# A change to a kernel

A Trainium2 kernel in raw Bass. Each change is traced through the code before it is run; then its result is given, and at the end why.

## The inputs

From the reference program:

~~~python
D_MODEL = 1024
BATCH = 1
SEQ = 256
DEPTH = 1
DEC_BATCH = 8
DEC_SEQ = 1
PAST_LEN = 256
PAGE_SIZE = 128
H_A = 4
DK_A = 128
DV_A = 128
W_A = H_A * DV_A
HGRN_CHUNK = 64
H_B = 4
DK_B = 64
DV_B = 2 * DK_B
QK_B = H_B * 2 * DK_B
W_B = H_B * DV_B
Q_BLOCK = 128
NEG_INF = -1e30
N_EXPERTS = 32
TOP_K = 4
D_FF = D_MODEL
SWIGLU_LIMIT = 7.0
SWIGLU_ALPHA = 1.702
MOE_BLOCK = 128
EPS = 1e-6
IN_SPLITS = (W_A, 2 * W_A, 3 * W_A, 4 * W_A, 4 * W_A + QK_B, 4 * W_A + 2 * QK_B,
             4 * W_A + 2 * QK_B + W_B, 4 * W_A + 2 * QK_B + W_B + D_MODEL)
D_IN = 4 * W_A + 2 * QK_B + W_B + 2 * D_MODEL
kernel_name = 'hgrn2_diffattn_moe_decoder_step'
~~~

The reference program's inputs, by name, type and shape:

~~~text
x_prompt: float32 [1, 256, 1024]
x_sample: float32 [8, 1, 1024]
cache_k: float32 [1, 20, 128, 4, 128]
cache_v: float32 [1, 20, 128, 4, 128]
state_hgrn: float32 [1, 8, 4, 128, 128]
page_table: int32 [8, 2]
c_prompt: float32 [1, 1024]
c_sample: float32 [8, 1024]
w_mod: float32 [1, 1024, 6144]
b_mod: float32 [1, 6144]
g_pre_mix: float32 [1, 1024]
g_post_mix: float32 [1, 1024]
g_pre_ffn: float32 [1, 1024]
g_post_ffn: float32 [1, 1024]
w_in: float32 [1, 1024, 5632]
hgrn_lb: float32 [2, 512]
g_hgrn: float32 [1, 4, 128]
lam_q1: float32 [1, 64]
lam_k1: float32 [1, 64]
lam_q2: float32 [1, 64]
lam_k2: float32 [1, 64]
g_subln: float32 [1, 128]
w_proj_a: float32 [1, 512, 1024]
w_proj_b: float32 [1, 512, 1024]
w_out: float32 [1, 1024, 1024]
w_router: float32 [1, 1024, 32]
b_router: float32 [1, 32]
w_gate_up: float32 [1, 32, 1024, 2048]
b_gate_up: float32 [1, 32, 2048]
w_down: float32 [1, 32, 1024, 1024]
b_down: float32 [1, 32, 1024]
~~~

## The kernel

This version passes the check below. Parts that the changes do not touch are left out, as marked.

~~~python
import math
from contextlib import ExitStack
import numpy as np
import concourse.bass as bass
from concourse import mybir
F32 = mybir.dt.float32
BF16 = mybir.dt.bfloat16
I32 = mybir.dt.int32
U32 = mybir.dt.uint32
ALU = mybir.AluOpType
ACT = mybir.ActivationFunctionType
AX = mybir.AxisListType.X
P = 128
D = 1024
KC = D // P
TP = 256
NS = 8
T = TP + NS
NCH = 3
# ... lines 20 to 23 left out
NHC = TP // CHUNK
# ... lines 25 to 27 left out
E = 32
TOPK = 4
M = 32
MAXB = E + T * TOPK // M + 1
# ... lines 32 to 38 left out
UNIT = 4096
# ... lines 40 to 53 left out
def constants():
    c = np.zeros((P, NCONST), np.float32)
    def put(name, a):
        at, w = CONST[name]
# ... lines 58 to 67 left out
    for h in range(H):
        for lo, q0, n in ((0, 0, 128), (128, 128, 256)):
            dist = (q0 + p)[:, None] - np.arange(n)[None, :]
            bias[:, h, lo:lo + n] = np.where(dist >= 0, -slopes[h] * dist, NEG)
    put("bias", bias.reshape(P, -1))
    put("scan", np.tile((np.arange(T) % CHUNK != 0) & (np.arange(T) < TP), (P, 1)))
# ... lines 74 to 93 left out
for _i, _u in enumerate(IN_ORDER):
# ... lines 95 to 100 left out
UNIT_AT = {u: n for n, u in enumerate(UNITS)}
# ... lines 102 to 108 left out
AUX = {n: i for i, n in enumerate(AUX_ORDER)}
PROJ_ORDER = [n for u in IN_ORDER for n in IN_NAMES[u]]
PROJ = {n: i for i, n in enumerate(PROJ_ORDER)}
NPROJ = len(PROJ_ORDER)
def build(nc, a, o):
    ctx = ExitStack()
    with ctx:
# ... lines 116 to 118 left out
        def S(name):
            if name not in sems:
                sems[name] = ctx.enter_context(nc.semaphore(name))
            return sems[name]
# ... lines 123 to 126 left out
        at = 12 * SLOT
# ... lines 128 to 160 left out
        tab = sb("tab", [1, E + 2], I32)
# ... lines 162 to 166 left out
        PB = [ctx.enter_context(nc.psum_tensor(f"PB{i}", [P, 512], F32)) for i in range(8)]
        def C(name, rows=P):
            at, w = CONST[name]
            return cst[0:rows, at:at + w]
# ... lines 171 to 180 left out
        at = base + 4096 + H * T
# ... lines 182 to 236 left out
        at = 0
        for n, w in (("ssq", 3), ("rs", 3), ("lb", 12), ("omlb", 4), ("lam", 8), ("egl", 16), ("nm", 16),
                     ("l", 16), ("r", 16), ("snm", 1), ("sl", 1), ("sr", 1), ("top", 24), ("idx", 24),
                     ("idf", 24), ("ge", 12), ("gs", 3), ("gr", 3), ("g", 12), ("grel", 12),
                     ("nb", 32), ("incl", 32), ("cmp", 32), ("first", NCH), ("y2", 6), ("vaT", 32), ("vbT", 32),
# ... lines 242 to 245 left out
        def sv(n, lo=0, hi=None, rows=P, r0=0):
            s, w = sm[n]
            return small[r0:rows, s + lo:s + (w if hi is None else hi)]
        mo = {}
# ... lines 250 to 255 left out
        mo["y_part"] = cst[:, CONST["scan"][0] - 64:CONST["scan"][0] + 448]
        mo["eq"] = attf[:, 0:NCH * TOPK * M]
        mo["Pm"] = attf[:, 384:384 + NCH * M]
        mo["PgT"] = attf[:, 480:480 + T]
# ... lines 260 to 279 left out
        x1r = big[:, 3 * UNIT:3 * UNIT + NCH * D].rearrange("p (c d) -> p c d", c=NCH)
        g2r = big[:, 4 * UNIT:4 * UNIT + 2 * D].rearrange("p (s d) -> p s d", s=2)
        outr = big[:, 5 * UNIT:5 * UNIT + NCH * D].rearrange("p (c d) -> p c d", c=NCH)
        out_sq = big[:, 2 * UNIT:2 * UNIT + 512]
        acc_of = {(0, 0): PB[0], (0, 1): PB[1], (1, 0): PB[2], (1, 1): PB[3]}
        GU = PB[4]
        DN, MISC, ACC2 = (PB[5 + ((AUX["pos"] + 1) + i) % 3] for i in range(3))
        def acc(c, half):
            return acc_of[c, half][:, :]
# ... lines 289 to 317 left out
        def _(sp):
# ... lines 319 to 339 left out
            for n, u in enumerate(UNITS):
# ... lines 341 to 348 left out
                elif u[0] == "sc":
                    src = wmod[:, 2 * u[1]:2 * u[1] + 2, D:2 * D]
                    dst = dst.rearrange("p (k n) -> p k n", k=2)
                elif u[0] == "in":
                    src = win[:, :, u[1] * 512 + u[2] * 256:u[1] * 512 + (u[2] + 1) * 256]
                    dst = dst.rearrange("p (k n) -> p k n", k=KC)
                elif u[0] == "pb":
# ... lines 356 to 365 left out
                if u == ("wo", 1):
# ... lines 367 to 369 left out
                    sp.wait_ge(S("out_stored"), 32)
# ... lines 371 to 376 left out
            for n in range(1, 4):
                load_unit(n)
            sp.wait_ge(S("merge_free"), 2 * KC)
            load_unit(7)
            sp.wait_ge(S("wo_half_used"), 1)
            load_unit(4)
            sp.wait_ge(S("yo_full"), 4)
            load_unit(5)
            sp.wait_ge(S("x_spilled"), 32)
            sp.wait_ge(S("x1_half"), 2 * NCH)
            sp.wait_ge(S("aux_full"), AUX["xa1"] + 1)
            load_unit(6)
            sp.wait_ge(S("aux_full"), AUX["rt1"] + 1)
            load_unit(9)
            sp.wait_ge(S("tab_ready"), 1)
            for n in range(NSLOT, NLOAD):
                e, u = (n - NSLOT) // NU, (n - NSLOT) % NU
                if n == NSLOT or u == 0:
                    before = sp.value_load(used_tab[0:1, e:e + 1], min_val=0, max_val=NU * MAXB)
                sp.wait_ge(S("w_used"), before + (u + 1))
                if n < NLOAD - 1:
                    load_unit(n)
                else:
                    src = a["w_down"][0, E - 1, 4 * P:8 * P, :].rearrange("(p r) n -> p (r n)", r=4)
                    for i, (r0, r1) in enumerate(LAST_ROWS):
                        cols = slice(r0 * D, r1 * D)
                        sp.dma_start(unit_slot(n)[:, cols], src[:, cols]).then_inc(S(f"piece{i}_landed"), 16)
            before = sp.value_load(used_tab[0:1, E - 2:E - 1], min_val=0, max_val=NU * MAXB)
            sp.wait_ge(S("w_used"), before + NU)
            sp.dma_start(x1r[:, 0:2, :], x_spill[0:TP, :].rearrange("(c p) d -> p c d", p=P)).then_inc(S("x1_back"), 16)
            sp.dma_start(g2r[:, 0, :], bass.AP(g_rows.tensor, 9 * D, [[0, P], [1, D]])).then_inc(S("g2_loaded"), 16)
            for j in range(4):
# ... lines 409 to 415 stand in the diff
            sp.wait_ge(S("samples_stored"), 64)
        @block.gpsimd
        def _(pool):
            pool.dma_start(pgt[0:1, :], a["page_table"].rearrange("(a b) n -> a (b n)", a=1)).then_inc(S("pg_loaded"), 16)
            pool.dma_start(mod[0:4, 0, :].rearrange("j (s n) -> j s n", s=2),
                           bass.AP(a["b_mod"].tensor, 0, [[256, 4], [D, 2], [1, 256]])).then_inc(S("bmod_loaded"), 16)
            pool.memset(mod[:, 1:3, :], 0.0).then_inc(S("zeroed"), 1)
            pool.wait_ge(S("hT_ready"), KC)
            pool.wait_ge(S("sh1_landed"), 32)
            pool.wait_ge(S("zeroed"), 1)
            for j in range(4):
                src = bass.AP(a["b_mod"].tensor, 2048 + j * 512, [[0, 9], [2048, 2], [1, 512]])
                pool.dma_start(mod[32 * j:32 * j + 9, 1:3, :], src).then_inc(S("bmod_loaded"), 16)
            for i, n in enumerate(("lam_q1", "lam_k1", "lam_q2", "lam_k2")):
                pool.dma_start(lamv[:, i, :], bass.AP(a[n].tensor, 0, [[0, P], [1, 64]])).then_inc(S("lam_loaded"), 16)
            pool.dma_start(bias_f[:, 0:2 * D], a["b_gate_up"][0]).then_inc(S("bias_loaded"), 16)
            for j in range(4):
                g = a["g_post_mix"] if j < 2 else a["g_post_ffn"]
                src = bass.AP(g.tensor, (j % 2) * 512, [[0, 32], [1, 512]])
                pool.dma_start(gpost[32 * j:32 * j + 32, :], src).then_inc(S("gpost_loaded"), 16)
            for j in range(2):
                src = bass.AP(a["g_pre_ffn"].tensor, j * 512, [[0, 32], [1, 512]])
                pool.dma_start(gpre[32 * j:32 * j + 32, :], src).then_inc(S("gpost_loaded"), 16)
            pool.dma_start(wr[:, :, :], a["w_router"][0].rearrange("(k p) e -> p k e", p=P)).then_inc(S("wr_loaded"), 16)
            pool.dma_start(br[:, :], bass.AP(a["b_router"].tensor, 0, [[0, P], [1, E]])).then_inc(S("wr_loaded"), 16)
            st_in = a["state_hgrn"][0].rearrange("b h k v -> h k b v")
            st_out = o[7][0].rearrange("b h k v -> h k b v")
            pool.wait_ge(S("pg_loaded"), 16)
            def pages(b, dst, cache, sem):
                for g in range(NPG):
                    page = pool.value_load(pgt[0:1, b * NPG + g:b * NPG + g + 1], min_val=0,
                                           max_val=a["cache_k"].shape[1] - 1)
# ... lines 448 to 480 left out
            for which, (g, first) in enumerate(((1, 0), (2, 2), (1, 2), (2, 0))):
# ... lines 482 to 491 left out
            for which, parts in ((3, ffn_scale_s), (2, ffn_shift_s)):
                for lo, hi, dst in parts:
                    pool.dma_start(dst, g_rows[which, 1:9, lo:hi]).then_inc(S("ffn_loaded"), 16)
            for which, parts in ((2, ffn_shift), (3, ffn_scale)):
                for lo, hi, dst in parts:
                    pool.dma_start(dst, bass.AP(g_rows.tensor, which * 9 * D + lo, [[0, P], [1, hi - lo]])
                                   ).then_inc(S("ffn_loaded"), 16)
            pool.wait_ge(S("x1_ready"), 1)
            pool.dma_start(x_spill[TP:T, :], x[0:NS, 2, :]).then_inc(S("x_spilled"), 16)
# ... lines 501 to 503 left out
            pool.dma_start(x_spill[P:TP, :], x1_last).then_inc(S("last_spilled"), 16)
# ... lines 505 to 507 left out
            for lo, hi, row in ffn_shift:
                pool.tensor_tensor(xn[:, 1, lo:hi], xn[:, 1, lo:hi], row, ALU.add).then_inc(S("h2_ready"), 1)
# ... lines 510 to 512 left out
            for j in range(4):
                for half in range(2):
                    pool.dma_start(b_down[half][32 * j:32 * j + 32, :], a["b_down"][0, :, half * 512:(half + 1) * 512]
                                   ).then_inc(S("bdown_loaded"), 16)
        @block.tensor
        def _(pe):
# ... lines 519 to 532 left out
            def first_mods(bank, i, kind):
                if i == 0:
                    pe.wait_ge(S("bmod_loaded"), 16)
                    pe.wait_ge(S("cT_ready"), 1)
                    for j in range(4):
                        pe.matmul(bank[32 * j:32 * j + 32, 0:256], ident[0:4, j:j + 1].to_broadcast([4, 32]),
                                  mod[0:4, 0, kind * 256:(kind + 1) * 256], start=True, stop=False,
                                  tile_position=(0, 32 * j))
# ... lines 541 to 562 left out
            def first_unit_shift():
                bank = begin("r4")
                pe.wait_ge(S("SH1p_ready"), 1)
                for half in range(2):
                    w = unit("in", FIRST, half)
                    for k in range(KC):
                        j = k % 4
                        mm = pe.matmul(bank[32 * j:32 * j + 32, half * 256:(half + 1) * 256], SH1p[:, k, :],
# ... lines 571 to 588 left out
            def mods_after(u, half):
                for _ in range(MODS_AFTER[2 * IN_ORDER.index(u) + half]):
# ... lines 591 to 602 left out
            def in_T(u, *between):
                for j, name in enumerate(IN_NAMES[u]):
# ... lines 605 to 621 left out
            def in_tok(u, *between):
                names = IN_NAMES[u]
                banks = [proj_bank(n) for n in names]
                for half in range(2):
                    w = unit("in", u, half)
                    for c in range(2):
                        for k in range(KC):
                            mm = pe.matmul(banks[c][:, half * 256:(half + 1) * 256], hT[:, k, c * P:(c + 1) * P],
                                           w[:, k * 256:(k + 1) * 256], start=(k == 0), stop=(k == KC - 1))
                        if half:
                            mm.then_inc(S("proj_full"), 1)
                        for step in between[3 * half + c]:
                            step[0](*step[1:])
                    for k in range(KC):
                        j = k % 4
                        mm = pe.matmul(banks[2][32 * j:32 * j + 32, half * 256:(half + 1) * 256], hT[:, k, T - 32:T],
                                       w[:, k * 256:(k + 1) * 256], start=(k < 4), stop=(k >= 4))
                    mm.then_inc(S("proj_full" if half else "tok_half"), 1)
                    mods_after(u, half)
                    for step in between[3 * half + 2]:
# ... lines 642 to 684 left out
            def rows_from(name, src, cols, n):
# ... lines 686 to 689 left out
                for h in range(H):
                    mm = tr(bank[0:n, h * P:(h + 1) * P], src[:, h, cols])
# ... lines 692 to 697 left out
            def sample_rows(name):
                bank = begin(name)
                pe.wait_ge(S("proj_free" if name == "vas" else "kk_ready"), PROJ["vas"] + 1 if name == "vas" else 1)
                for h in range(H):
                    out = bank[32 * h:32 * h + NS, 0:P]
                    if name == "vas":
                        mm = pe.matmul(out, C("selt"), tok[:, h * P:(h + 1) * P], start=True, stop=True,
                                       tile_position=(0, 32 * h))
                    else:
                        mm = pe.matmul(out, KK[:, h, TP:T], ident, start=True, stop=True, tile_position=(0, 32 * h))
# ... lines 708 to 714 left out
            def outer(pair, b):
# ... lines 716 to 718 left out
                for i in range(2):
                    r = 32 * (2 * pair + i)
                    full(pe.matmul(banks[i][:, :], tok[r:r + NS, 0:P], vm[r:r + NS, 4 * b:4 * b + 4, :],
                                   start=True, stop=True, tile_position=(r, 0)))
# ... lines 723 to 815 left out
            in_tok(6, [(rows_from, "qs", QT, slice(TP, T), NS)],
                   [(rows_from, "tok0", KT_, slice(0, P), P)],
                   [(rows_from, "tok1", KT_, slice(P, 2 * P), P)],
                   [(rows_from, "toks", KT_, slice(TP, T), NS)],
# ... lines 820 to 866 left out
            def out_rows(c, i, lo=0, hi=KC):
                for s in range(lo, hi):
# ... lines 869 to 872 left out
            def x1_T(c, first, *names):
                n = rows_of[c]
                for i, name in enumerate(names):
# ... lines 876 to 910 left out
            for c in range(2):
                for half in range(2):
                    zero(acc(c, half), 512)
# ... lines 914 to 923 left out
            mm.then_inc(S("totals_full"), 1)
            def down_biases():
                pe.wait_ge(S("bdown_loaded"), 16 * 8)
                pe.wait_ge(S("gate_T_ready"), 1)
                for c in range(2):
                    for half in range(2):
                        for j in range(4):
                            rows = slice(32 * j, 32 * j + 32)
                            pe.matmul(acc(c, half)[rows, :], gate_T[rows, c * E:(c + 1) * E], b_down[half][rows, :],
                                      start=False, stop=False, tile_position=(32 * j, 32 * j))
                for j in range(4):
                    rows = slice(32 * j, 32 * j + 32)
                    pe.matmul(ACC2[rows, 0:256], gate_T[rows, 2 * E:3 * E],
                              b_down[j // 2][rows, (j % 2) * 256:(j % 2 + 1) * 256],
                              start=False, stop=False, tile_position=(32 * j, 32 * j))
# ... lines 939 to 947 left out
            def scatter_prompt(last, chunks=(0, 1)):
                for c in chunks:
                    for half in range(2):
                        rows = slice(64 * half + 32 * c, 64 * half + 32 * c + 32)
                        mm = pe.matmul(acc(c, half), mo["PgT"][rows, c * P:(c + 1) * P], mo["y"][rows, :],
                                       start=False, stop=last, tile_position=(64 * half + 32 * c, 0))
                return mm
            def scatter_samples(last):
                for j in range(4):
                    rows = slice(32 * j, 32 * j + 32)
                    mm = pe.matmul(ACC2[32 * j:32 * j + NS, 0:256], mo["PgT"][rows, TP:T],
                                   mo["y"][rows, (j % 2) * 256:(j % 2 + 1) * 256], start=False, stop=last,
                                   tile_position=(32 * j, 32 * j))
                mm.then_inc(S("scattered"), 1)
            def gates_T():
                for c in range(NCH):
                    n = rows_of[c]
                    for j in range(4):
                        mm = pe.matmul(GU[32 * j:32 * j + 32, c * P:c * P + n], mo["Pg"][0:n, c * M:(c + 1) * M],
                                       ident[0:n, 0:n], start=True, stop=True, tile_position=(0, 32 * j))
# ... lines 968 to 983 left out
            def rest(e, b):
# ... lines 985 to 994 left out
                    for u in range(2):
# ... lines 996 to 999 left out
                        for r in range(4):
                            if in_pieces:
                                for i, (r0, _r1) in enumerate(LAST_ROWS):
                                    if r == r0:
                                        pe.wait_ge(S(f"piece{i}_landed"), 16 * (len(UNITS[i::4]) + 1))
                            for half in range(2):
                                j = 2 * half + r % 2
                                mm = pe.matmul(DN[32 * j:32 * j + 32, :], mo["actT"][:, (4 * u + r) * M:(4 * u + r + 1) * M],
                                               w[:, r * D + half * 512:r * D + (half + 1) * 512],
                                               start=(u == 0 and r < 2), stop=(u == 1 and r >= 2))
                        mm.then_inc(S("w_used"), 1)
            pe.wait_ge(S("P_ready"), 1)
            pe.wait_ge(S("h2_ready"), NCH + 2)
            gather()
            pe.wait_ge(S("aux_free"), AUX["rt1"] + 1)
            zero(ACC2, 256)
            pe.wait_ge(S("sel_ready"), 1)
            pe.wait_ge(S("totals_read"), 1)
            blocks_of_first = pe.alloc_register("blocks_of_first")
            pe.reg_mov(blocks_of_first, 1)
            for e in range(E):
                if e == 2:
                    down_biases()
                if e == 0:
                    with pe.Fori(0, blocks_of_first) as b:
                        gate_up(e, b)
                        pe.wait_ge(S("tab_ready"), 1)
                        pe.reg_load(blocks_of_first, tab[0:1, 1:2])
                        rest(e, b)
                    continue
                first = pe.value_load(tab[0:1, e:e + 1], min_val=0, max_val=MAXB)
                last = pe.value_load(tab[0:1, e + 1:e + 2], min_val=1, max_val=MAXB)
                with pe.Fori(first, last) as b:
                    gate_up(e, b)
                    rest(e, b)
            nblocks = pe.value_load(tab[0:1, E:E + 1], min_val=1, max_val=MAXB)
# ... lines 1036 to 1054 stand in the diff
        @block.scalar
        def _(act):
            chain = {}
            def do(ins, sem="act_link"):
                chain[sem] = chain.get(sem, 0) + 1
                ins.then_inc(S(sem), 1)
                act.wait_ge(S(sem), chain[sem])
            for dst, src in ((vrows[VG1:VG1 + 8, :], a["g_pre_mix"].rearrange("a (k p) -> (a k) p", p=P)),
                             (vrows[VG2:VG2 + 8, :], a["g_pre_ffn"].rearrange("a (k p) -> (a k) p", p=P)),
                             (vrows[VLB:VLB + 8, :], a["hgrn_lb"].rearrange("a (k p) -> (a k) p", p=P)),
                             (vrows[VGA:VGA + 4, :], a["g_hgrn"][0]),
                             (vrows[VGB:VGB + 1, :], a["g_subln"])):
                act.dma_start(dst, src).then_inc(S("small_loaded"), 16)
            act.dma_start(x[0:NS, 2, :], a["x_sample"][:, 0, :]).then_inc(S("x_loaded"), 16)
            act.wait_ge(S("vt_ready"), 1)
            do(act.activation(VTs[:, 0:72], VT[:, 0:72], ACT.Sigmoid), "csig_ready")
            act.wait_ge(S("ssq_zero"), 1)
            do(act.activation(sv("sl"), eps[:, :], ACT.Sqrt))
            act.wait_ge(S("x_loaded"), 32)
            for c in (0, 2):
                n = rows_of[c]
                do(act.activation(hTf[0:n, 0:D], x[0:n, c, :], ACT.Square,
                                  accum_out=sv("ssq", c, c + 1, n)))
            act.wait_ge(S("ssq_zero"), 2)
            do(act.activation(sv("rs"), sv("ssq"), ACT.Sqrt, scale=1.0 / D, bias=eps[:, :]), "rms_ready")
            act.wait_ge(S("xn_ready"), 1)
            do(act.activation(xn[0:NS, 2, :], x[0:NS, 2, :], ACT.Copy, scale=sv("rs", 2, 3, NS)), "xn_ready")
            for k in range(KC):
                act.wait_ge(S("aux_full"), AUX[f"xt{k}"] + 1)
                act.wait_ge(S("aux_free"), AUX[f"xt{k}"])
                do(act.activation(hT[:, k, :], aux(f"xt{k}")[:, 0:T], ACT.Copy))
                act.nop().then_inc(S("aux_free"), 1)
# ... lines 1087 to 1094 left out
            def prompt_exp(h, m):
                i = 2 * h + m
                act.wait_ge(S("s_ready"), i + 1)
                for q, (lo, hi) in enumerate(((0, P), (P, 3 * P))):
                    c = 2 * i + q
                    s = att[h % 2][:, m, lo:hi]
                    do(act.activation(s, s, ACT.Exp, bias=sv("nm", c, c + 1), accum_out=sv("l", c, c + 1)), "p_ready")
# ... lines 1102 to 1117 left out
            act.dma_start(o[3][0, 0].rearrange("(c p) h n -> p c (h n)", p=P), vb[:, :, :]).then_inc(S("out_stored"), 16)
# ... lines 1119 to 1127 left out
            act.dma_start(o[6][0, :, 0].rearrange("b h n -> b (h n)"), vbs[:, :]).then_inc(S("out_stored"), 16)
# ... lines 1129 to 1132 left out
            for j, (h, m) in enumerate(((1, 0), (1, 1), (2, 0), (2, 1))):
# ... lines 1134 to 1146 left out
            do(act.activation(LN[:, :, 0:TP], LN[:, :, 0:TP], ACT.Exp))
            do(act.activation(sv("egl").rearrange("p (h c) -> p h c", h=H),
                              GC[:, :, CHUNK - 1:TP:CHUNK], ACT.Exp), "egl_ready")
# ... lines 1150 to 1152 left out
            do(act.activation(sP, sP, ACT.Exp, bias=sv("snm", rows=64), accum_out=sv("sl", rows=64)), "sp_ready")
# ... lines 1154 to 1157 left out
            for j in range(KC):
                if j == 3:
                    act.wait_ge(S("ob_ready"), 1)
                    do(act.activation(KDf, OBf, ACT.Square), "sqb_ready")
# ... lines 1162 to 1167 left out
            do(act.activation(ETf, OAf, ACT.Square), "sqa_ready")
# ... lines 1169 to 1175 left out
            def y_square(c, i):
# ... lines 1177 to 1183 left out
                do(act.activation(squares[0:n, :], src[0:n, :], ACT.Square,
                                  accum_out=sv("y2", 2 * c + i, 2 * c + i + 1, n)), "squares_ready")
# ... lines 1186 to 1188 left out
                                  aux(name)[:, :].rearrange("p (k t) -> p k t", k=4), ACT.Copy), f"x1T{c}_copied")
                act.nop().then_inc(S("aux_free"), 1)
            act.wait_ge(S("rows_stored"), 144)
            for step, c in enumerate(CHUNKS):
                n = rows_of[c]
                if c == 1:
                    act.wait_ge(S("aux_free"), AUX["xa0"])
                    for i in range(2):
                        x1T_copy(0, i, f"xa{i}")
                y_square(c, 0)
                y_square(c, 1)
                act.wait_ge(S("squares_summed"), 2 * step + 1)
                do(act.activation(sv("rs", c, c + 1, n), sv("rs", c, c + 1, n), ACT.Sqrt, scale=1.0 / D,
                                  bias=eps[0:n, :]), "roots_ready")
                for i in range(2):
                    act.wait_ge(S("x1_half"), 2 * step + i + 1)
                    cols = slice(i * 512, (i + 1) * 512)
                    do(act.activation(squares[0:n, :], x1_of(c)[0:n, cols], ACT.Square,
                                      accum_out=sv("s2", 2 * c + i, 2 * c + i + 1, n)), "squares_ready")
                if c == 1:
                    act.wait_ge(S("aux_free"), AUX["xb0"])
                    for i in range(2):
                        x1T_copy(1, i, f"xb{i}")
                act.wait_ge(S("squares_summed"), 2 * step + 2)
                do(act.activation(sv("rs2", c, c + 1, n), sv("rs2", c, c + 1, n), ACT.Sqrt, scale=1.0 / D,
                                  bias=eps[0:n, :]), "roots_ready")
            for step, c in enumerate(CHUNKS):
                n = rows_of[c]
                act.wait_ge(S("top_ready"), step + 1)
                do(act.activation(sv("ge", 4 * c, 4 * c + 4, n), sv("top", 8 * c, 8 * c + 4, n), ACT.Exp,
                                  bias=sv("gr", c, c + 1, n), accum_out=sv("gs", c, c + 1, n)), "ge_ready")
# ... lines 1220 to 1259 stand in the diff
            for h in range(2):
                act.wait_ge(S(f"s0_{h}_stored"), 32)
        @block.vector
        def _(dve):
            chain = {}
            def do(ins, sem="dve_link"):
                chain[sem] = chain.get(sem, 0) + 1
                ins.then_inc(S(sem), 1)
                dve.wait_ge(S(sem), chain[sem])
            def bank(name):
                dve.wait_ge(S("aux_full"), AUX[name] + 1)
                return aux(name)
            def ts(out, in_, s1, s2, op0, op1=None, sem="dve_link"):
                do(dve.tensor_scalar(out, in_, s1, s2, op0, op1) if op1 is not None
                   else dve.tensor_scalar(out, in_, s1, None, op0), sem)
            def tt(out, x0, x1, op, sem="dve_link"):
                do(dve.tensor_tensor(out, x0, x1, op), sem)
            def stt(out, x0, s, x1, op0, op1, sem="dve_link"):
                do(dve.scalar_tensor_tensor(out, x0, s, x1, op0, op1), sem)
            def copy(out, in_, sem="dve_link"):
                do(dve.tensor_copy(out, in_), sem)
            do(dve.memset(small[:, :], 0.0))
            do(dve.memset(eps[:, :], EPS), "ssq_zero")
            do(dve.memset(cT[:, :, :], 0.0))
            do(dve.memset(SH1p[:, :, :], 0.0))
            do(dve.memset(sv("g"), -1.0))
            copy(VT[:, 0:NV], bank("vt")[:, 0:NV])
            dve.nop().then_inc(S("aux_free"), 1)
            dve.nop().then_inc(S("vt_ready"), 1)
            l0, l1 = VT[:, VLB:VLB + 4], VT[:, VLB + 4:VLB + 8]
            tt(sv("lb", 0, 4), l0, l1, ALU.max)
# ... lines 1291 to 1300 left out
            do(dve.reciprocal(sv("rs"), sv("rs")), "xn_ready")
            for c in range(2):
                ts(xn[:, c, :], x[:, c, :], sv("rs", c, c + 1), None, ALU.mult)
            dve.nop().then_inc(S("xn_ready"), 1)
            def mod_rows(g):
# ... lines 1306 to 1312 left out
                else:
                    tt(mod[64:128, g, :], mod[64:128, g, :], gpost[64:128, :], ALU.mult)
                    stt(mod[0:64, g, :], mod[0:64, g, :], 1.0, gpre[:, :], ALU.add, ALU.mult)
                dve.nop().then_inc(S("mod_free"), 1)
            def scale_cols(A, b4, kind, gains):
                src = b4.rearrange("p (q j r) -> p j q r", q=4, j=4)[:, 2 * kind:2 * kind + 2, :, 0:9]
                for j in range(2):
                    g = VT[:, gains + 4 * j:gains + 4 * j + 4].unsqueeze(2).to_broadcast([P, 4, 9])
                    stt(A[:, 4 * j:4 * j + 4, :], src[:, j], 1.0, g, ALU.add, ALU.mult)
# ... lines 1322 to 1332 left out
            for q in range(2):
                g = VT[:, VG1 + q:VG1 + 8:2].unsqueeze(2).to_broadcast([P, 4, 9])
                stt(A1[:, q:KC:2, :], src[:, q], 1.0, g, ALU.add, ALU.mult)
            dve.wait_ge(S("aux_free"), AUX["mt0"])
            free()
            tt(hT[:, :, TP:T], hT[:, :, TP:T], A1[:, :, 1:9], ALU.mult)
            for k in range(KC):
                ts(hT[:, k, 0:TP], hT[:, k, 0:TP], A1[:, k, 0:1], None, ALU.mult, sem="hT_ready")
            dve.wait_ge(S("lbe_ready"), 1)
            tt(sv("lb", 0, 4), sv("lb", 4, 8), sv("lb", 8, 12), ALU.add)
            do(dve.reciprocal(sv("lb", 0, 4), sv("lb", 0, 4)))
# ... lines 1344 to 1354 left out
            tt(hT[:, :, TP:T], hT[:, :, TP:T], SH1[:, :, 1:9], ALU.add)
            for k in range(KC):
                ts(hT[:, k, 0:TP], hT[:, k, 0:TP], SH1[:, k, 0:1], None, ALU.add, sem="hT_ready")
# ... lines 1358 to 1362 left out
            for j in range(H):
                ts(QT[:, j, 0:TP], QT[:, j, 0:TP], b4_cols[:, j, 0:1], None, ALU.add)
            tt(QT[:, :, TP:T], QT[:, :, TP:T], b4_cols[:, :, 1:9], ALU.add, "q_shifted")
# ... lines 1366 to 1372 left out
            for i in range(2):
                cols = slice(i * D, (i + 1) * D)
                for part in range(3):
                    copy(biases[32 * part:32 * part + 32, cols], bias_f[:, cols])
                    if part < 2:
                        copy(bias_t, biases[32 * part:32 * part + 32, cols])
                        tt(bias_f[:, cols], bias_f[:, cols], bias_t, ALU.subtract)
            def rows_out(name, dst, ready=None):
                copy(dst, bank(name)[0:dst.shape[0], 0:dst.shape[1]])
                free()
                if ready:
                    dve.nop().then_inc(S(ready), 1)
# ... lines 1385 to 1391 left out
            def biased(h, m):
# ... lines 1393 to 1398 left out
                for q, (lo, hi) in enumerate(((0, P), (P, 3 * P))):
                    do(dve.tensor_reduce(sv("nm", 2 * i + q, 2 * i + q + 1), s[:, m, lo:hi], AX, ALU.max, negate=True))
                dve.nop().then_inc(S("s_ready"), 1)
            def difference(h):
                s = att[h % 2]
                dve.wait_ge(S("p_ready"), 4 * h + 4)
                do(dve.reciprocal(sv("r", 4 * h, 4 * h + 4), sv("l", 4 * h, 4 * h + 4)))
                ts(sv("r", 4 * h + 2, 4 * h + 4), sv("r", 4 * h + 2, 4 * h + 4), sv("lam", 4, 5), None, ALU.mult)
                for q, (lo, hi) in enumerate(((0, P), (P, 3 * P))):
                    r0, r1 = sv("r", 4 * h + q, 4 * h + q + 1), sv("r", 4 * h + 2 + q, 4 * h + 3 + q)
                    ts(s[:, 0, lo:hi], s[:, 0, lo:hi], r0, None, ALU.mult)
                    stt(pr(h)[:, lo:hi], s[:, 1, lo:hi], r1, s[:, 0, lo:hi], ALU.mult, ALU.add)
# ... lines 1411 to 1414 left out
            def out_b(h):
                copy(OB[:, h, 0:TP], bank(f"ob{h}")[:, 0:TP])
                free()
            def out_a(h):
                copy(OA[:, h, 0:TP], bank(f"oa{h}")[:, 0:TP])
# ... lines 1420 to 1460 left out
            for h in range(H):
                last = GC[:, h, CHUNK - 1:TP:CHUNK].unsqueeze(2).to_broadcast([P, NHC, CHUNK])
                tt(LN[:, h, 0:TP].rearrange("p (c t) -> p c t", c=NHC), last,
                   GC[:, h, 0:TP].rearrange("p (c t) -> p c t", c=NHC), ALU.subtract)
# ... lines 1465 to 1467 left out
            tt(AQ[:, :, 0:TP], AQ[:, :, 0:TP], ET[:, :, 0:TP], ALU.mult)
# ... lines 1469 to 1473 left out
            tt(self_prod, QT[:, :, TP:T].rearrange("p h b -> p b h"), KT_[:, :, TP:T].rearrange("p h b -> p b h"), ALU.mult)
# ... lines 1475 to 1480 left out
            do(dve.tensor_reduce(sv("snm", rows=64), sP, AX, ALU.max, negate=True))
            dve.nop().then_inc(S("ss_ready"), 1)
            dve.wait_ge(S("egl_ready"), 1)
            tt(LN[:, :, 0:TP], LN[:, :, 0:TP], KK[:, :, 0:TP], ALU.mult)
# ... lines 1485 to 1489 left out
            do(dve.reciprocal(sv("sr", rows=64), sv("sl", rows=64)))
            lamc = C("lamc", 64)
            stt(sv("coef", rows=64), lamc[:, 1:2], sv("lam", 4, 5, 64), lamc[:, 0:1], ALU.mult, ALU.add)
            tt(sv("sr", rows=64), sv("sr", rows=64), sv("coef", rows=64), ALU.mult)
            ts(sC, C("pair", 64), sv("sr", rows=64), None, ALU.mult)
# ... lines 1495 to 1509 left out
            def chunk_state(c):
                b = bank(f"kv{c}")
                for h in range(H):
# ... lines 1513 to 1515 left out
                    else:
                        i = h * NHC + c
                        stt(SA[:, c, h, :], SA[:, c - 1, h, :], sv("egl", i, i + 1), kv, ALU.mult, ALU.add)
# ... lines 1519 to 1523 left out
            def sample_states(pair, b2):
                for h in range(2 * pair, 2 * pair + 2):
                    dve.wait_ge(S(f"s0_{h % 2}_loaded"), 16 * (pair + 1))
                    b = bank(f"ou{h}{b2}")
                    for i in range(4):
                        s = 4 * b2 + i
                        stt(S0[:, h % 2, s, :], S0[:, h % 2, s, :], FG[:, h, TP + s:TP + s + 1],
# ... lines 1531 to 1534 left out
            def head_sum(branch, msf):
                for i in range(3):
                    cols = slice(i * 352, (i + 1) * 352)
                    ts(msf[:, cols], bank(f"n{branch}{i}")[:, 0:352], 1.0 / DV, None, ALU.mult)
                    free()
                dve.nop().then_inc(S("ms_ready"), 1)
            def head_norm(branch, OT, ms, msf):
# ... lines 1542 to 1544 left out
                else:
                    for h in range(H):
                        stt(OT[:, h, :], OT[:, h, :], sv("gsl"), ms[:, h, :], ALU.mult, ALU.mult)
# ... lines 1548 to 1560 left out
            tt(OB[:, :, TP:T], sv("vbT").rearrange("p (h b) -> p h b", h=H),
# ... lines 1562 to 1565 left out
            copy(own_queries, AQ[:, :, TP:T].rearrange("p h b -> p b h"), "spread_ready")
# ... lines 1567 to 1569 left out
            tt(OB[:, :, TP:T], OB[:, :, TP:T], bank("sv")[:, 0:H * NS].rearrange("p (h b) -> p h b", h=H), ALU.add)
# ... lines 1571 to 1585 left out
            copy(OA[:, :, TP:T], b[:, 0:H * NS].rearrange("p (h b) -> p h b", h=H))
# ... lines 1587 to 1592 left out
            for h in range(H):
                stt(OA[:, h, :], OA[:, h, :], VT[:, VGA + h:VGA + h + 1], agT[:, h, :], ALU.mult, ALU.mult)
# ... lines 1595 to 1612 left out
            def y_gain(c, i):
# ... lines 1614 to 1616 left out
                cols = slice(i * 512, (i + 1) * 512)
                src = bank(f"ys{i}") if c == 2 else PB[2 * c + i]
                tt(xn[0:n, c, cols], src[0:n, :], G[0:n, c // 2, cols], ALU.mult)
                if c == 2:
                    free()
            def sum_y(c):
                n = rows_of[c]
                dve.wait_ge(S("squares_ready"), 4 * CHUNKS.index(c) + 2)
                tt(sv("rs", c, c + 1, n), sv("y2", 2 * c, 2 * c + 1, n), sv("y2", 2 * c + 1, 2 * c + 2, n), ALU.add,
                   "squares_summed")
            def residual(c):
                n = rows_of[c]
                dve.wait_ge(S("roots_ready"), 2 * CHUNKS.index(c) + 1)
                do(dve.reciprocal(sv("rs", c, c + 1, n), sv("rs", c, c + 1, n)))
                for i in range(2):
                    cols = slice(i * 512, (i + 1) * 512)
                    stt(x1_of(c)[0:n, cols], xn[0:n, c, cols], sv("rs", c, c + 1, n), x[0:n, c, cols], ALU.mult, ALU.add,
# ... lines 1634 to 1640 left out
            def scale2(c):
                n = rows_of[c]
                dve.wait_ge(S("roots_ready"), 2 * CHUNKS.index(c) + 2)
                do(dve.reciprocal(sv("rs2", c, c + 1, n), sv("rs2", c, c + 1, n)))
            def h2_rows(c):
                n = rows_of[c]
                dve.wait_ge(S("ffn_loaded"), 16 * 7)
                for lo, hi, row in ffn_scale_s if c == 2 else ffn_scale:
                    stt(xn[0:n, c, lo:hi], x[0:n, c, lo:hi], sv("rs2", c, c + 1, n), row, ALU.mult, ALU.mult)
                for lo, hi, row in ffn_shift_s if c == 2 else ffn_shift:
                    tt(xn[0:n, c, lo:hi], xn[0:n, c, lo:hi], row, ALU.add)
                dve.nop().then_inc(S("h2_ready"), 1)
            def read_logits(c):
                n = rows_of[c]
                at = E if c == 2 else 0
                stt(lg[0:n, c, :], bank(f"rt{c}")[0:n, 0:E], sv("rs2", c, c + 1, n), sv("lcon", at, at + E, n),
# ... lines 1657 to 1685 left out
            tt(hT[:, :, TP:T], bank("xs")[:, 0:KC * NS].rearrange("p (k b) -> p k b", k=KC), A2[:, :, 1:9], ALU.mult)
# ... lines 1687 to 1702 left out
            for lo, hi, row in ffn_scale:
                stt(xn[:, 1, lo:hi], x1_last[:, lo:hi], sv("rs2", 1, 2), row, ALU.mult, ALU.mult)
# ... lines 1705 to 1717 left out
            stt(sv("first"), pos[:, :, 0], 1.0, mask[:, :, 0], ALU.add, ALU.mult)
# ... lines 1719 to 1721 left out
            dve.wait_ge(S("totals_full"), 1)
            tt(over, GU[:, 0:E].unsqueeze(2).to_broadcast([P, E, 9]),
               C("steps").unsqueeze(1).to_broadcast([P, E, 9]), ALU.is_gt, "totals_read")
            do(dve.memset(mo["PgT"], 0.0), "pgT_ready")
# ... lines 1726 to 1729 left out
            do(dve.memset(tab[0:1, :], 0))
            copy(tab[0:1, 1:E + 1], sv("incl", rows=1))
            ts(tab[0:1, E + 1:E + 2], sv("incl", E - 1, E, rows=1), -1.0, None, ALU.add)
            ts(used_tab[0:1, :], sv("incl", rows=1), -1.0, float(NU), ALU.add, ALU.mult)
# ... lines 1734 to 1739 left out
            stt(place, sv("cmp").unsqueeze(1).to_broadcast([P, NCH, E]), float(M), pos, ALU.mult, ALU.add)
# ... lines 1741 to 1746 left out
            for step, c in enumerate(CHUNKS):
                n = rows_of[c]
                dve.wait_ge(S("ge_ready"), step + 1)
                do(dve.reciprocal(sv("gs", c, c + 1, n), sv("gs", c, c + 1, n)))
# ... lines 1751 to 1759 left out
            nblocks = dve.value_load(tab[0:1, E:E + 1], min_val=1, max_val=MAXB)
            before_last = dve.value_load(tab[0:1, E + 1:E + 2], min_val=1, max_val=MAXB)
            def expert_block(b):
# ... lines 1763 to 1769 left out
                dve.tensor_reduce(P3, eq_sum, AX, ALU.add).then_inc(S("P_ready"), 1)
                dve.wait_ge(S("gates_turned"), b + 1)
                dve.tensor_reduce(Pg3, eqG_sum, AX, ALU.add).then_inc(S("pg_ready"), 1)
                dve.wait_ge(S("w_used"), b * NU + 4)
                dve.tensor_scalar(mo["lin"], GU[64:128, :], 1.0 + LIMIT, 1.0 - LIMIT, ALU.min, ALU.max
                                  ).then_inc(S("lin_ready"), 1)
                dve.wait_ge(S("lin_ready"), b + 1)
                dve.wait_ge(S("sig_ready"), b + 1)
                dve.scalar_tensor_tensor(mo["lin"], GU[0:64, :], LIMIT, mo["lin"], ALU.min, ALU.mult
                                         ).then_inc(S("gu_free"), 1)
                dve.wait_ge(S("gu_free"), b + 1)
                for h in range(2):
                    cols = slice(h * 256, (h + 1) * 256)
                    mm = dve.scalar_tensor_tensor(act_rows[64 * h:64 * h + 64, :], mo["sig"][:, cols], SIG_MAX,
                                                  mo["lin"][:, cols], ALU.min, ALU.mult)
                mm.then_inc(S("act_ready"), 1)
                dve.wait_ge(S("act_ready"), b + 1)
                dve.transpose(mo["actT"].rearrange("p (k m) -> p k m", m=M),
                              act_rows.rearrange("p (u i r) -> p u r i", u=2, r=4)).then_inc(S("actT_ready"), 1)
                dve.wait_ge(S("gathered"), b + 2)
                dve.transpose(mo["xT"], MISC[:, 0:256]).then_inc(S("xT_ready"), 1)
            with dve.Fori(0, before_last) as b:
                expert_block(b)
                dve.wait_ge(S("y_copied"), b + 1)
                for j in range(4):
                    rows, other = slice(32 * j, 32 * j + 32), slice(32 * (j ^ 1), 32 * (j ^ 1) + 32)
                    mm = dve.tensor_tensor(mo["y"][rows, :], DN[rows, :], mo["y_part"][other, :], ALU.add)
                mm.then_inc(S("y_ready"), 1)
            expert_block(before_last)
            dve.wait_ge(S("x1_back"), 80)
            dve.wait_ge(S("g2_loaded"), 80)
            def gained(c, half):
# ... lines 1802 to 1828 stand in the diff
        "w_router", "b_router", "w_gate_up", "b_gate_up", "w_down", "b_down"]
_OUTS = [(1, TP, D), (NS, 1, D), (1, 1, TP, H, DV), (1, 1, TP, H, DV), (1, 1, H, P, DV),
         (1, NS, 1, H, DV), (1, NS, 1, H, DV), (1, NS, H, P, DV)]
def kernel(**inputs):
    import concourse.bacc as bacc
    from concourse.bass_utils import run_bass_kernel_spmd
    nc = bacc.Bacc("TRN2", target_bir_lowering=False, num_devices=1)
    arrays, aps = {}, {}
    given = {n: np.ascontiguousarray(inputs[n]) for n in _INS}
    given["consts"] = constants()
    for name, v in given.items():
        arrays[f"in_{name}"] = v
        aps[name] = nc.dram_tensor(f"in_{name}", v.shape, mybir.dt.from_np(v.dtype), kind="ExternalInput").ap()
    outs = [nc.dram_tensor(f"out_{i}", s, F32, kind="ExternalOutput").ap() for i, s in enumerate(_OUTS)]
    build(nc, aps, outs)
    r = run_bass_kernel_spmd(nc, [arrays], core_ids=[0])
    return tuple(r.results[0][f"out_{i}"] for i in range(len(_OUTS)))
~~~

## The check

Each version is built for the chip and then run in the instruction-level simulator with its race detector on. The run must end, and the outputs must be finite and agree with the reference within bounds. A version can fail by a data race, a semaphore race, a deadlock, NaN or inf, wrong values, a read of memory that it has not written, or a refusal by the build. The simulator fills memory that was never written with NaN and refuses most reads of bytes that still belong to an earlier tile.

## Change 1, to the kernel above

~~~diff
--- before.py
+++ after.py
@@ -409,7 +409,7 @@
                 cols = slice(j * 256, (j + 1) * 256)
                 sp.dma_start(x1r[32 * j:32 * j + NS, 2, 0:256], x_spill[TP:T, cols]).then_inc(S("x1_back"), 16)
                 sp.dma_start(g2r[32 * j:32 * j + NS, 1, 0:256], g_rows[1, 1:9, cols]).then_inc(S("g2_loaded"), 16)
-            for j in range(2):
+            for j in range(4):
                 sp.wait_ge(S("final_ready"), 3)
                 sp.dma_start(o[1][:, 0, j * 256:(j + 1) * 256], outr[32 * j:32 * j + NS, 2, 0:256]
                              ).then_inc(S("samples_stored"), 16)
@@ -1036,19 +1036,23 @@
             pe.wait_ge(S("pgT_ready"), nblocks + 1)
             pe.wait_ge(S("y_copied"), nblocks)
             pe.matmul(GU[0:32, 0:P], C("onehot_e"), ident, start=True, stop=True)
+            for i, (j, c) in enumerate(((0, 0), (2, 0), (1, 1), (3, 1), (1, 0), (3, 0), (0, 1), (2, 1))):
+                if i == 4:
+                    pe.wait_ge(S("totals_full"), 5)
+                rows = slice(32 * j, 32 * j + 32)
+                mm = pe.matmul(acc(c, j // 2), mo["PgT"][rows, c * P:(c + 1) * P], mo["y_part"][rows, :],
+                               start=False, stop=i >= 4, tile_position=(32 * j, 0))
+                if i < 4:
+                    mm.then_inc(S("totals_full"), 1)
+                elif i == 5 or i == 7:
+                    mm.then_inc(S("scattered"), 1)
             for j in range(4):
                 rows = slice(64 * (j // 2), 64 * (j // 2) + 64)
                 mm = pe.matmul(ACC2[32 * j:32 * j + NS, 0:256], mo["PgT"][rows, TP:T],
                                mo["y_part"][rows, (j % 2) * 256:(j % 2 + 1) * 256], start=False, stop=True,
                                tile_position=(64 * (j // 2), 32 * j))
             mm.then_inc(S("scattered"), 1)
-            for c in range(2):
-                for half in range(2):
-                    rows = slice(64 * half, 64 * half + 64)
-                    mm = pe.matmul(acc(c, half), mo["PgT"][rows, c * P:(c + 1) * P], mo["y_part"][rows, :],
-                                   start=False, stop=True, tile_position=(64 * half, 0))
-                mm.then_inc(S("scattered"), 1)
-            pe.wait_ge(S("m2_ready"), 1)
+            pe.wait_ge(S("m2_ready"), 5)
             for j in range(4):
                 mm = pe.matmul(GU[32 * j:32 * j + 32, 0:1], C("onehot_e"), sv("y2", 4, 5), start=True, stop=True)
             mm.then_inc(S("samples_summed"), 1)
@@ -1220,40 +1224,50 @@
             act.wait_ge(S("last_spilled"), 16)
             act.wait_ge(S("tab_ready"), 1)
             nblocks = act.value_load(tab[0:1, E:E + 1], min_val=1, max_val=MAXB)
-            with act.Fori(0, nblocks) as b:
+            before_last = act.value_load(tab[0:1, E + 1:E + 2], min_val=1, max_val=MAXB)
+            def gated(b):
                 act.wait_ge(S("w_used"), b * NU + 4)
                 act.activation(mo["sig"], GU[0:64, :], ACT.Sigmoid, scale=ALPHA).then_inc(S("sig_ready"), 1)
                 act.wait_ge(S("gates_turned"), b + 2)
                 act.activation(mo["PgT"], GU[:, 0:T], ACT.Copy).then_inc(S("pgT_ready"), 1)
+            def parts(b):
                 act.wait_ge(S("w_used"), b * NU + NU)
                 act.wait_ge(S("y_ready"), b + 1)
                 act.activation(mo["y_part"], DN[:, :], ACT.Copy).then_inc(S("y_copied"), 1)
+            with act.Fori(0, before_last) as b:
+                gated(b)
+                parts(b)
+            gated(before_last)
             do(act.activation(sv("sl"), eps[:, :], ACT.Sqrt))
-            act.wait_ge(S("scattered"), nblocks + 1)
-            do(act.activation(out_sq[:, 0:256], ACC2[:, 0:256], ACT.Square, accum_out=sv("y2", 4, 5)), "m2_ready")
-            for c in range(2):
-                act.wait_ge(S("scattered"), nblocks + 2 + c)
-                for half in range(2):
-                    if half:
-                        act.wait_ge(S("gain_read"), 2 * c + 2)
-                    do(act.activation(out_sq, acc(c, half), ACT.Square,
-                                      accum_out=sv("y2", 2 * c + half, 2 * c + half + 1)), "m2_ready")
+            parts(before_last)
+            def block_squares(c, half):
+                do(act.activation(out_sq, acc(c, half), ACT.Square,
+                                  accum_out=sv("y2", 2 * c + half, 2 * c + half + 1)), "m2_ready")
             def root(c):
                 act.wait_ge(S("m2_summed"), c + 1)
                 do(act.activation(sv("rs", c, c + 1), sv("ssq", c, c + 1), ACT.Sqrt, scale=1.0 / D,
                                   bias=eps[:, :]), "mrms_ready")
+            act.wait_ge(S("scattered"), nblocks + 1)
+            block_squares(0, 0)
+            act.wait_ge(S("gain_read"), 1)
+            block_squares(0, 1)
+            act.wait_ge(S("scattered"), nblocks + 2)
+            block_squares(1, 0)
             root(0)
+            act.wait_ge(S("gain_read"), 3)
+            block_squares(1, 1)
+            act.wait_ge(S("scattered"), nblocks + 3)
+            do(act.activation(out_sq[:, 0:256], ACC2[:, 0:256], ACT.Square, accum_out=sv("y2", 4, 5)), "m2_ready")
+            root(1)
             act.wait_ge(S("samples_summed"), 1)
             do(act.activation(sv("rs", 2, 3), GU[:, 0:1], ACT.Sqrt, scale=1.0 / D, bias=eps[:, :]), "mrms_ready")
-            root(1)
-            for c in range(2):
-                act.wait_ge(S("final_ready"), c + 1)
-                act.dma_start(o[0][0, c * P:(c + 1) * P, :], outr[:, c, :]).then_inc(S("out_stored"), 16)
-            act.wait_ge(S("final_ready"), 3)
-            for j in range(2, 4):
-                act.dma_start(o[1][:, 0, j * 256:(j + 1) * 256], outr[32 * j:32 * j + NS, 2, 0:256]
-                              ).then_inc(S("samples_stored"), 16)
-            act.wait_ge(S("out_stored"), 16 * 4)
+            act.wait_ge(S("final_ready"), 1)
+            act.dma_start(o[0][0, 0:P, :], outr[:, 0, :]).then_inc(S("out_stored"), 16)
+            for half, ready in ((0, 2), (1, 4)):
+                act.wait_ge(S("final_ready"), ready)
+                cols = slice(half * 512, (half + 1) * 512)
+                act.dma_start(o[0][0, P:TP, cols], outr[:, 1, cols]).then_inc(S("out_stored"), 16)
+            act.wait_ge(S("out_stored"), 16 * 5)
             act.wait_ge(S("samples_stored"), 16 * 4)
             act.wait_ge(S("tok_stored"), 16 * 3)
             act.wait_ge(S("st_stored"), 16)
@@ -1802,27 +1816,30 @@
                 cols = slice(half * 512, (half + 1) * 512)
                 tt(outr[:, c, cols], acc(c, half), g2r[:, 0, cols], ALU.mult, "gain_read")
             def summed(c):
-                dve.wait_ge(S("m2_ready"), 2 * c + 3)
+                dve.wait_ge(S("m2_ready"), 2 * c + 2)
                 tt(sv("ssq", c, c + 1), sv("y2", 2 * c, 2 * c + 1), sv("y2", 2 * c + 1, 2 * c + 2), ALU.add,
                    "m2_summed")
-            def finished(c):
+            def inverted(c):
+                dve.wait_ge(S("mrms_ready"), c + 1)
                 do(dve.reciprocal(sv("rs", c, c + 1), sv("rs", c, c + 1)))
-                stt(outr[:, c, :], outr[:, c, :], sv("rs", c, c + 1), x1r[:, c, :], ALU.mult, ALU.add, "final_ready")
-            dve.wait_ge(S("m2_ready"), 1)
-            tt(outr[:, 2, 0:256], ACC2[:, 0:256], g2r[:, 1, 0:256], ALU.mult, "gain_read")
+            def finished(c, lo, hi):
+                stt(outr[:, c, lo:hi], outr[:, c, lo:hi], sv("rs", c, c + 1), x1r[:, c, lo:hi], ALU.mult, ALU.add,
+                    "final_ready")
             for c in range(2):
-                dve.wait_ge(S("scattered"), nblocks + 2 + c)
+                dve.wait_ge(S("scattered"), nblocks + 1 + c)
                 gained(c, 1)
-                dve.wait_ge(S("m2_ready"), 2 * c + 2)
+                dve.wait_ge(S("m2_ready"), 2 * c + 1)
                 gained(c, 0)
                 summed(c)
-            dve.wait_ge(S("mrms_ready"), 1)
-            finished(0)
-            dve.wait_ge(S("mrms_ready"), 2)
-            do(dve.reciprocal(sv("rs", 2, 3), sv("rs", 2, 3)))
-            dve.wait_ge(S("mrms_ready"), 3)
-            finished(1)
+            inverted(0)
+            finished(0, 0, D)
+            dve.wait_ge(S("m2_ready"), 5)
+            tt(outr[:, 2, 0:256], ACC2[:, 0:256], g2r[:, 1, 0:256], ALU.mult, "gain_read")
+            inverted(1)
+            finished(1, 0, 512)
+            inverted(2)
             stt(outr[:, 2, 0:256], outr[:, 2, 0:256], sv("rs", 2, 3), x1r[:, 2, 0:256], ALU.mult, ALU.add, "final_ready")
+            finished(1, 512, D)
 _INS = ["x_prompt", "x_sample", "cache_k", "cache_v", "state_hgrn", "page_table", "c_prompt", "c_sample",
         "w_mod", "b_mod", "g_pre_mix", "g_post_mix", "g_pre_ffn", "g_post_ffn", "w_in", "hgrn_lb", "g_hgrn",
         "lam_q1", "lam_k1", "lam_q2", "lam_k2", "g_subln", "w_proj_a", "w_proj_b", "w_out",
~~~

### Trace

1. The hunks in order.
- SP: the sample stores run for j in 0..3 instead of 0..1, each behind `final_ready` 3, each adding 16 to `samples_stored`.
- PE: the four 64-row scatters into `acc(c, half)` (PB0..PB3) become eight 32-row matmuls placed before the ACC2 scatter. The first four increment `totals_full`, with a wait for 5 at i == 4. The order of `scattered` changes. The `m2_ready` wait goes from 1 to 5.
- ACT: the loop is peeled into `gated` and `parts`, and the dummy Sqrt moves before the last `parts`. Squares and roots are reordered. The output stores are split (`out_stored` 80), and the sample stores are removed.
- DVE: new thresholds on `scattered`, `m2_ready` and `mrms_ready`. `finished` is split by columns, and the ACC2 gain moves later.

2. PE matmuls, with rows 32j and bank PB[2c + j//2].
- i=0 (j0,c0) PB0; i=1 (j2,c0) PB1; i=2 (j1,c1) PB2; i=3 (j3,c1) PB3.
- i=4 (j1,c0) PB0; i=5 (j3,c0) PB1; i=6 (j0,c1) PB2; i=7 (j2,c1) PB3.
- PB0 gets rows 0..63, PB1 rows 64..127, PB2 rows 0..63, PB3 rows 64..127. These are the same sums as the old `rows = slice(64 * half, 64 * half + 64)`, each with one `stop`.
- Operand start partitions 32j equal the tile row, and the output is 128 partitions by 512 fp32, one bank.

3. Do two row tiles write one bank together? The Trainium skill, page "PSUM — Partial Sum Buffer", says different row tiles must not access one bank at once and that software has to synchronise them.
- Within each group of four the banks are distinct.
- Between the groups stands `pe.wait_ge(S("totals_full"), 5)`. The printed code has one earlier increment, `mm.then_inc(S("totals_full"), 1)`, which DVE awaits with value 1. So 1 + 4 = 5 needs all four matmuls, and all increments come from PE.
- Any further increment of `totals_full` would sit in lines left out.
- Earlier writes to PB0..PB3 come from `scatter_prompt` in `rest`, whose ordering lines are left out, and from `down_biases` and `zero`. The removed scatter followed the same waits `pgT_ready` and `y_copied` and carried no waits of its own, so none is lost.
- The ACC2 loop writes partition group 32j for each j, which are distinct quadrants.

4. `scattered`. The old ACT wait of nblocks + 1 for the first tail increment fixes the base at nblocks. New values: i=5 gives +1 (PB0 and PB1 done), i=7 gives +2 (PB2 and PB3 done), ACC2 gives +3. PB0's last write is i=4, before i=5. The Trainium skill, page "TensorE: Matmul & The Clock Gate", states that matmuls end in program order, also across tiles, so the increment on i=5 covers i=4. ACT waits for +1, +2 and +3, and DVE for +1 and +2. These match.

5. ACT peeling. `tab[E+1]` is `incl[E-1] - 1`, which is nblocks − 1. The loop runs b = 0..nblocks−2 and the tail runs b = nblocks−1, so `sig_ready`, `pgT_ready` and `y_copied` keep their totals. The waits in `parts(before_last)` are those of the old last trip. The dummy Sqrt writes `sv("sl")`, which no later printed line reads, and it is self-waited. The Copy into `y_part` follows the Sqrt. The copy function is filler in every table set, so its result is unaffected.

6. ACT and DVE on the four banks. ACT counts `m2_ready` as sq(0,0)=1, sq(0,1)=2, sq(1,0)=3, sq(1,1)=4, ACC2=5.
- What is the base of `gain_read`? In the old code the ACC2 gain gave 1 and gained(0,1) gave 2, and ACT waited `2 * c + 2` = 2. The base is therefore 0. New values: gained(0,1)=1, (0,0)=2, (1,1)=3, (1,0)=4, ACC2=5.
- PB0: ACT reads first, and DVE gained(0,0) waits `m2_ready` 1.
- PB1: DVE reads first, and ACT waits `gain_read` 1.
- PB2: ACT reads first, and DVE waits `m2_ready` 3.
- PB3: DVE reads first, and ACT waits `gain_read` 3.
- ACC2: ACT reads after `scattered` +3, and DVE waits `m2_ready` 5, which carries the PE completion along.
- Each bank has one reader at a time. `out_sq` rewrites are separated by `do`.

7. Statistics.
- `summed(0)` waits 2 and reads `y2` 0 and 1. `summed(1)` waits 4 and reads `y2` 2 and 3.
- `mrms_ready`: root(0)=1, root(1)=2, samples=3, matching `inverted(c)` with c + 1.
- PE waits `m2_ready` 5 before reading `sv("y2", 4, 5)`, and 5 is exactly the ACC2 square.
- The write to `GU[:, 0:1]` follows the last `PgT` copy through `pgT_ready` nblocks + 1. ACT reads it after `samples_summed`.

8. Is there a cycle?
- ACT sq00 needs only PE. DVE gained(0,1) needs PE plus `x1_back` and `g2_loaded`, whose loads SP issues before its `final_ready` wait.
- Then ACT sq01, DVE gained(0,0) and summed(0), DVE gained(1,1), ACT sq10, root(0) (`m2_summed` 1 is met), and sq11 (`gain_read` 3 needs nothing later than `m2_ready` 2).
- Then the ACC2 square, with DVE gained(1,0) and summed(1), root(1), the PE sum and the sample root.
- DVE runs inverted(0), finished(0), the wait for 5, inverted(1) and inverted(2). Every wait is met, so there is no deadlock.

9. `final_ready` comes from DVE alone, each increment self-waited: finished(0)=1, finished(1,0:512)=2, samples=3, finished(1,512:D)=4.
- ACT stores chunk 0 at 1, chunk 1 columns 0:512 at 2, and columns 512:1024 at 4.
- SP stores the samples at 3, reading `outr[32j:32j+8, 2, 0:256]`, which is disjoint from the later write `outr[:, 1, 512:1024]`.
- The four sample stores cover 1024 columns and total 64, matching both waits.

10. `out_stored`. The earlier two stores give 32, awaited by SP at line 369. The old total was 32 + 32 = 64, and the new total is 32 + 48 = 80 = `16 * 5`. The wait is for the full count, so no partial total can meet it.

11. Reuse of a semaphore name. `totals_full` values 2..5 arrive long after DVE's wait for 1. PE passed `totals_read` 1, incremented by the instruction behind that wait, before the expert loop. The new increments are therefore ordered after it. PE waiting on its own matmul increments stalls only until they complete.

12. Weighing. Counts, bank exclusion and coverage all close, and no cycle appears. The riskiest new access is the second group of 32-row matmuls writing PB0..PB3 from other row tiles. It is closed by `pe.wait_ge(S("totals_full"), 5)`, given the single earlier increment that is printed. The forecast is a pass.

Verdict before the run: it passes the check (chance of passing: 77 in 100).

### Result

The version passed the check.

## Why change 1 passed

A near version failed with a data race:

~~~text
PsumBankConflict: PSUM bank conflict (core 0): PE WRITE(PB0) and the earlier PE WRITE(PB0) both use PSUM bank 0, partitions 0-31, and nothing orders them: the earlier instruction is PE instruction #5032 and engine PE is only synchronized with PE instructions through #5030. PSUM collision: two Tensor Engine matmuls from different row tiles (stationary operands at SBUF partitions 0 and 32, tiling mode 32x128) write the same PSUM bank quadrant (partitions 0-127 and 0-127) without ordering. The PE array runs different row tiles of one tiling mode concurrently; on trn2 this is NRT error 1004 (PSUM_COLLISION) at 4 or more fp32 columns per matmul and silently wrong sums at 1-2 columns.
[cut]
~~~

From that version to this one:

~~~diff
--- before.py
+++ after.py
@@ -1038,8 +1038,12 @@
             pe.matmul(GU[0:32, 0:P], C("onehot_e"), ident, start=True, stop=True)
             for i, (j, c) in enumerate(((0, 0), (2, 0), (1, 1), (3, 1), (1, 0), (3, 0), (0, 1), (2, 1))):
+                if i == 4:
+                    pe.wait_ge(S("totals_full"), 5)
                 rows = slice(32 * j, 32 * j + 32)
                 mm = pe.matmul(acc(c, j // 2), mo["PgT"][rows, c * P:(c + 1) * P], mo["y_part"][rows, :],
                                start=False, stop=i >= 4, tile_position=(32 * j, 0))
-                if i == 5 or i == 7:
+                if i < 4:
+                    mm.then_inc(S("totals_full"), 1)
+                elif i == 5 or i == 7:
                     mm.then_inc(S("scattered"), 1)
             for j in range(4):
~~~

The tightest place is the eight 32-row matmuls. Each of PB0..PB3 is now written from two row tiles: PB0 from rows 0 and 32, PB1 from 64 and 96, PB2 from 32 and 0, PB3 from 96 and 64.

The deciding rule comes from the Trainium skill, page "PSUM — Partial Sum Buffer": different row tiles may not access one bank at the same time, and software must synchronise them. The message agrees, adding that row tiles of one tiling mode run concurrently. Ending in program order does not prevent overlap.

The change keeps the rule with `mm.then_inc(S("totals_full"), 1)` for `i < 4` and `pe.wait_ge(S("totals_full"), 5)` at `i == 4`. One earlier printed increment plus four gives 5, so the first group is complete before the second starts.

The near version lacks exactly these lines. Its message names PB0 and stationary operands at partitions 0 and 32, likely `(0, 0)` at i = 0 and `(1, 0)` at i = 4.

The old scatter needed no such wait: each bank got one matmul of 64 rows. Neither version was run on a chip (not run); the simulator pass settles nothing there.

The trace in hindsight. Step 3 decided it: it applied the row-tile rule and closed it with `pe.wait_ge(S("totals_full"), 5)`, counting 1 + 4.

Step 10 is false in "at line 369": that line is left out, and `sp.wait_ge(S("out_stored"), 32)` is the line after it. Its totals, 32 + 48 = 80, hold.

Step 3 rested on left-out lines for the single earlier `totals_full` increment and for ordering against `scatter_prompt`. The second was closable: the first four matmuls use rows 0, 64, 32, 96 for PB0..PB3, the same row tiles as `64 * half + 32 * c`, and the last four stand behind `pe.wait_ge(S("totals_full"), 5)`, which covers the earlier matmuls. Steps 4, 6 and 10 inferred semaphore bases from old waits. The pass settles these doubts for the simulator only.

To carry over. When a matmul is split into narrower row tiles that accumulate into the same PSUM bank and quadrant, list bank and row tile for each matmul. Check that every pair of one tiling mode sharing a bank and quadrant from different row tiles has a wait that covers the earlier matmul, or an explicit drain, between them, and that the count waited for includes prior increments of that semaphore.
